# A change to a kernel

A Trainium2 kernel in Tile. Each change is traced through the code before it is run; then its result is given, and at the end why.

## The inputs

From the reference program:

~~~python
D_MODEL = 1024
BATCH = 1
SEQ = 256
DEPTH = 2
MEM_LEN = 256
N_MIXERS = 4
GROUP_WIDTH = D_MODEL // 4
MIX_WIDTH = N_MIXERS * GROUP_WIDTH
HEAD_DIM = 64
N_HEADS_GROUP = GROUP_WIDTH // HEAD_DIM
NORM_EPS = 1e-6
CONV_WIDTH = 4
LRU_BLOCKS = N_HEADS_GROUP
LRU_C = 8.0
SB_QBLOCK = 128
SSM_HEADS = N_HEADS_GROUP
SSM_HEAD_DIM = HEAD_DIM
SSM_INNER = SSM_HEADS * SSM_HEAD_DIM
SSM_NGROUPS = 2
SSM_STATE = 128
SSM_CHUNK = 128
SSM_CONV_CH = SSM_INNER + 2 * SSM_NGROUPS * SSM_STATE
MOBA_BLOCK = 256
MOBA_TOPK = 3
MOBA_QCHUNK = 32
ROPE_THETA = 10000.0
XATTN_HEADS = 4
XATTN_HEAD_DIM = D_MODEL // XATTN_HEADS
MOE_GROUPS = 4
MOE_EXPERTS_PER_GROUP = 4
MOE_EXPERTS = MOE_GROUPS * MOE_EXPERTS_PER_GROUP
MOE_TOPK = 2
MOE_FF = D_MODEL // 4
IN_SPLITS = (GROUP_WIDTH, GROUP_WIDTH, 3 * GROUP_WIDTH, SSM_INNER, SSM_CONV_CH, SSM_HEADS, 3 * GROUP_WIDTH)
IN_WIDTH = sum(IN_SPLITS)
kernel_name = 'hybrid_hymba_rglru_sb_ssd_moba_hmoe'
~~~

The reference program's inputs, by name, type and shape:

~~~text
x: float32 [1, 256, 1024]
mem: float32 [1, 256, 1024]
mix_norm_g: float32 [2, 1024]
w_in: float32 [2, 1024, 3076]
lru_conv_w: float32 [2, 4, 256]
lru_conv_b: float32 [2, 256]
lru_wr: float32 [2, 4, 64, 64]
lru_br: float32 [2, 256]
lru_wi: float32 [2, 4, 64, 64]
lru_bi: float32 [2, 256]
lru_lambda: float32 [2, 256]
ssm_conv_w: float32 [2, 4, 768]
ssm_conv_b: float32 [2, 768]
ssm_dt_bias: float32 [2, 4]
ssm_a_log: float32 [2, 4]
ssm_d: float32 [2, 4]
group_norm_g: float32 [2, 1024]
w_out: float32 [2, 1024, 1024]
xattn_norm_g: float32 [2, 1024]
mem_norm_g: float32 [2, 1024]
xattn_wq: float32 [2, 1024, 1024]
xattn_wkv: float32 [2, 1024, 2048]
xattn_wo: float32 [2, 1024, 1024]
ffn_norm_g: float32 [2, 1024]
router_group_w: float32 [2, 1024, 4]
router_group_b: float32 [2, 4]
router_expert_w: float32 [2, 1024, 16]
router_expert_b: float32 [2, 16]
expert_w1: float32 [2, 16, 1024, 256]
expert_w3: float32 [2, 16, 1024, 256]
expert_w2: float32 [2, 16, 256, 1024]
final_norm_g: float32 [1024]
~~~

## The kernel

This version passes the check below. Parts that the changes do not touch are left out, as marked.

~~~python
import math
from contextlib import ExitStack
import numpy as np
import concourse.bass as bass
from concourse import mybir
F32 = mybir.dt.float32
F32R = mybir.dt.float32r
I32 = mybir.dt.int32
AF = mybir.ActivationFunctionType
ALU = mybir.AluOpType
AX = mybir.AxisListType
ET = mybir.EngineType
PS = bass.MemoryType.PSUM
P = 128
D = 1024
T = 256
DEPTH = 2
NK = D // P
EPS = 1e-6
NE = 16
CAP = 64
NPAIR = NE // 2
NAMES = (["xs", "B", "C", "z", "lx", "lg", "bq", "bk", "mq", "mk", "mv"] + [f"o{g}" for g in range(4)]
         + [f"k{h}" for h in range(4)] + [f"v{h}" for h in range(4)] + [f"q{h}" for h in range(4)] + [f"wo{h}" for h in range(4)]
         + [f"e{e}{c}" for e in range(NE) for c in "abc"])
CHUNK = {n: i for i, n in enumerate(NAMES)}
NCHUNK = len(NAMES)
NV = 260
HL = 3
PRM = {}
_o = 0
for _n, _w in (("g_mix", 8), ("g_x", 8), ("g_mem", 8), ("g_ffn", 8), ("g_grp", 8), ("lcw", 8), ("lcb", 2), ("lbr", 2),
               ("lbi", 2), ("lam", 2), ("scw", 24), ("scb", 6), ("dsk", 2), ("dtb", 4), ("alog", 4), ("rb", 20),
               ("wr", 256), ("wi", 256), ("wrt", 160)):
    PRM[_n] = (_o, _o + _w)
    _o += _w
NPRM = _o
CST = {}
_o = 0
for _n, _w in (("ident", 128), ("gt", 128), ("ge", 128), ("lt", 128), ("le", 128), ("ones", 128), ("rot", 128), ("cos", 256),
               ("sin", 256), ("neg", 128), ("iota", 64), ("rank", 4)):
    CST[_n] = (_o, _o + _w)
    _o += _w
NCST = _o
def constants():
    c = np.zeros((P, NCST), np.float32)
    def put(n, v):
        c[:, CST[n][0]:CST[n][1]] = v
    p, f = np.arange(P)[:, None], np.arange(P)[None, :]
    put("ident", p == f)
    put("gt", p > f)
    put("ge", p >= f)
    put("lt", p < f)
    put("le", p <= f)
    put("ones", 1.0)
    rot = np.zeros((P, P), np.float32)
    for b in range(0, P, 64):
        for i in range(32):
            rot[b + 32 + i, b + i] = -1.0
            rot[b + i, b + 32 + i] = 1.0
    put("rot", rot)
    half = 32
    inv = np.power(np.float32(10000.0), -np.arange(half, dtype=np.float32) / np.float32(half)).astype(np.float32)
    ang = (np.arange(T, dtype=np.float32)[:, None] * inv[None, :]).astype(np.float32)
    put("cos", np.tile(np.cos(ang).T, (4, 1)))
    put("sin", np.tile(np.sin(ang).T, (4, 1)))
    put("neg", np.where(f > p, np.float32(-1e30), np.float32(0)))
    put("iota", np.broadcast_to(np.arange(1, 65, dtype=np.float32), (P, 64)))
    put("rank", np.broadcast_to(np.arange(4, 0, -1, dtype=np.float32), (P, 4)))
    return c
def body(tc, nc, a, dbg=None):
    V, A, G, TE = nc.vector, nc.scalar, nc.gpsimd, nc.tensor
    dbg = dbg or (lambda *x: None)
    def fb(ap):
        return ap.bitcast(F32)
    with ExitStack() as es:
        def pool(name, **kw):
            return es.enter_context(tc.tile_pool(name=name, **kw))
        cp = pool("const", bufs=1)
        sp = pool("state", bufs=1)
# ... lines 81 to 83 left out
        tp = pool("opT", bufs=1)
        kp = pool("scr", bufs=1)
        sm = pool("small", bufs=2)
        pp = pool("psum", bufs=8, space=PS)
        def ps():
            return pp.tile([P, 512], F32, name="ps", tag="ps")
        cst = cp.tile([P, NCST], F32, name="cst")
        nc.scalar.dma_start(cst, a["cst"])
        def C(n):
            return cst[:, CST[n][0]:CST[n][1]]
        ident = C("ident")
        half2 = cp.tile([P, 2], F32, name="half2")
        G.memset(half2, -0.5)
        tiny = cp.tile([P, 1], F32, name="tiny")
        G.memset(tiny, 1e-36)
        cnt = cp.tile([P, DEPTH, NE], F32, name="cnt")
        def run(rounds, dq):
            x = sp.tile([P, 2, D], F32, name="x")
            dq.dma_start(x, a["x"].rearrange("(b p) d -> p b d", p=P))
            last = []
            def after(ins, to):
                tc.add_manual_dep(ins.ins, to.ins.name, mybir.DependencyInfo(mybir.DependencyClass.NoSync, mybir.DependencyReason.DATA),
                                  reason="pieces in order")
            def big(tag):
                return kp.tile([P, 2048], F32, name=tag, tag=tag)
            def t2():
                return kp.tile([P, 2, T], F32, name="t2", tag="t2", bufs=8)
            def t1(n=256):
                return kp.tile([P, n], F32, name="t1", tag="t1", bufs=4)
            def chunk(l, n, into=None):
                w = wp.tile([P, NK * NV], F32, name="w", tag="w") if into is None else into
                if n == "bv":
                    dq.dma_start(w, a["wv"][l])
                else:
                    w = w[:, 0:2048]
                    dq.dma_start(w, a["ws"][l * NCHUNK + CHUNK[n]])
                return w
            def power(ms):
                r = sm.tile([P, 2], F32, name="rstd")
                G.tensor_tensor(r, ms, half2, op=ALU.pow)
                return r
            def norm(src, xn):
                ss = sm.tile([P, 2], F32, name="ss")
                A.activation(xn[:, 0, :], src[:, 0, :], AF.Square, accum_out=ss[:, 0:1])
                V.scalar_tensor_tensor(xn[:, 1, :], src[:, 1, :], 1.0, src[:, 1, :], op0=ALU.mult, op1=ALU.mult,
                                       accum_out=ss[:, 1:2])
                V.tensor_scalar(ss, ss, 1.0 / D, EPS, op0=ALU.mult, op1=ALU.add)
                r = power(ss)
                A.activation(xn[:, 0, :], src[:, 0, :], AF.Copy, scale=r[:, 0:1])
                V.tensor_scalar(xn[:, 1, :], src[:, 1, :], r[:, 1:2], None, op0=ALU.mult)
                return r
            def rows2(tag):
                return big(tag).rearrange("p (b d) -> p b d", b=2)
            def transposed(xn):
                for kk in range(NK // 2):
                    t = ps().rearrange("p (a t) -> p a t", a=2)
                    for i in range(2):
                        for b in range(2):
                            k = 2 * kk + i
                            TE.transpose(t[:, i, b * P:(b + 1) * P], xn[:, b, k * P:(k + 1) * P], ident)
                    for i in range(2):
                        yield 2 * kk + i, t[:, i, :]
            def split(hi, lo, src, scale=None):
                if scale is None:
                    return A.activation(hi, src, AF.Copy), V.tensor_tensor(lo, src, fb(hi), op=ALU.subtract)
                return (A.activation(hi, src, AF.Copy, scale=scale),
                        V.scalar_tensor_tensor(lo, src, scale, fb(hi), op0=ALU.mult, op1=ALU.subtract))
            def normT(src, g, h, tag):
                xn = rows2(tag)
                norm(src, xn)
                for k, t in transposed(xn):
                    split(h[0][:, k, :], h[1][:, k, :], t, g[:, k:k + 1])
                return h
            def opT():
                return tp.tile([P, NK, T], F32R, name="th"), tp.tile([P, NK, T], F32R, name="tl")
            def parts():
                return yp.tile([P, 2, T], F32R, name="yh"), yp.tile([P, 2, T], F32R, name="yl")
            def wsplit(w):
                n = w.shape[-1]
                wh = hp.tile([P, 2 * NV], F32R, name="wh", tag="wh")[:, 0:n]
                wl = hp.tile([P, 2 * NV], F32R, name="wl", tag="wl")[:, 0:n]
                for ins in split(wh, wl, w):
                    if len(last) >= HL:
                        after(ins, last[-HL])
                return wh, wl
            def proj_fm(w, h):
                o = ps().rearrange("p (a t) -> p a t", a=2)
                for c in range(4):
                    wh, wl = wsplit(w[:, c * 512:(c + 1) * 512])
                    for k in range(2):
                        kk = 2 * c + k
                        for j in range(2):
                            f = slice(k * 256 + j * P, k * 256 + (j + 1) * P)
                            first = kk == 0 and j == 0
                            TE.matmul(o[:, j, :], wh[:, f], h[0][:, kk, :], start=first, stop=False, skip_group_check=True)
                            TE.matmul(o[:, j, :], wh[:, f], h[1][:, kk, :], start=False, stop=False, skip_group_check=True)
                            mm = TE.matmul(o[:, j, :], wl[:, f], h[0][:, kk, :], start=False, stop=kk == NK - 1, skip_group_check=True)
                    last.append(mm)
                return o
            def proj_tm(w, n, h):
                if n > 256:
                    o = [ps()[:, 0:n] for _ in range(2)]
                else:
                    bank = ps()
                    o = [bank[:, 0:n], bank[:, n:2 * n]]
                for c in range(4):
                    wh, wl = wsplit(w[:, 2 * c * n:2 * (c + 1) * n])
                    for k in range(2):
                        kk = 2 * c + k
                        f = slice(k * n, (k + 1) * n)
                        for b in range(2):
                            t = slice(b * P, (b + 1) * P)
                            first = kk == 0 and (b == 0 or n > 256)
                            TE.matmul(o[b], h[0][:, kk, t], wh[:, f], start=first, stop=False, skip_group_check=True)
                            TE.matmul(o[b], h[0][:, kk, t], wl[:, f], start=False, stop=False, skip_group_check=True)
                            mm = TE.matmul(o[b], h[1][:, kk, t], wh[:, f], start=False, stop=kk == NK - 1, skip_group_check=True)
                    last.append(mm)
                return o
            def proj_out(w, y, r=None):
                for n in range(2):
                    o = [ps(), ps()]
                    for k in range(2):
                        p = 2 * n + k
                        wh, wl = wsplit(w[:, p * 512:(p + 1) * 512])
                        for b in range(2):
                            t = slice(b * P, (b + 1) * P)
                            TE.matmul(o[b], y[0][:, k, t], wh, start=k == 0, stop=False)
                            TE.matmul(o[b], y[0][:, k, t], wl, start=False, stop=False)
                            mm = TE.matmul(o[b], y[1][:, k, t], wh, start=False, stop=k == 1)
                        last.append(mm)
                    for b in range(2):
                        s = x[:, b, n * 512:(n + 1) * 512]
                        if r is None:
                            V.tensor_tensor(s, s, o[b], op=ALU.add)
                        else:
                            V.scalar_tensor_tensor(s, o[b], r[:, b:b + 1], s, op0=ALU.mult, op1=ALU.add)
            def log1p(out, e, n, name):
                d = sm.tile([P, n], F32, name=name + "d")
                V.tensor_scalar(d, e, 2.0, None, op0=ALU.add)
                r = sm.tile([P, n], F32, name=name + "r")
                V.reciprocal(r, d)
                s = sm.tile([P, n], F32, name=name + "s")
                V.tensor_tensor(s, e, r, op=ALU.mult)
                q = sm.tile([P, n], F32, name=name + "q")
                V.tensor_tensor(q, s, s, op=ALU.mult)
                h = sm.tile([P, n], F32, name=name + "h")
                V.tensor_scalar(h, q, 1.0 / 17, None, op0=ALU.mult)
                for k in (15, 13, 11, 9, 7, 5, 3):
                    V.scalar_tensor_tensor(h, h, 1.0 / k, q, op0=ALU.add, op1=ALU.mult)
                V.scalar_tensor_tensor(h, h, 1.0, s, op0=ALU.add, op1=ALU.mult)
                V.tensor_scalar(out, h, 2.0, None, op0=ALU.mult)
            prms = {}
            def params(l):
                prm = cp.tile([P, NPRM], F32, name="prm", bufs=2)
                G.dma_start(prm, a["prm"][l])
                prms[l] = prm
            def par(l, n):
                return prms[l][:, PRM[n][0]:PRM[n][1]]
            mems = {}
            def memory(l):
                m = rows2("bv")
                G.dma_start(m, a["mem"].rearrange("(b p) d -> p b d", p=P))
                mT = sp.tile([P, NK, T], F32R, name="mTh"), sp.tile([P, NK, T], F32R, name="mTl")
                mems[l] = dict(mT=normT(m, par(l, "g_mem"), mT, "OT"))
                mems[l]["k"] = sp.tile([P, NK, T], F32, name="kT")
                mems[l]["v"] = sp.tile([P, 2, D], F32, name="vm")
            def memory_key(l, h):
                o = proj_fm(chunk(l, f"k{h}"), mems[l]["mT"])
                A.copy(mems[l]["k"][:, 2 * h:2 * h + 2, :], o)
            def memory_value(l, h):
                o = proj_tm(chunk(l, f"v{h}"), 256, mems[l]["mT"])
                for b in range(2):
                    A.copy(mems[l]["v"][:, b, h * 256:(h + 1) * 256], o[b])
            def rows(h):
                return slice(64 * (h % 2), 64 * (h % 2) + 64)
            def at(h):
                return 2 * (h % 2) + h // 2
            def mixers(l, fill):
                def pr(n):
                    return par(l, n)
                prm = prms[l]
                sw2 = sm.tile([P, 30], F32, name="sw2")
                V.tensor_scalar(sw2, prm[:, PRM["scw"][0]:PRM["scb"][1]], 0.5, None, op0=ALU.mult)
                lb2 = sm.tile([P, 4], F32, name="lb2")
                V.tensor_scalar(lb2, prm[:, PRM["lbr"][0]:PRM["lbi"][1]], 0.5, None, op0=ALU.mult)
                c4 = sm.tile([P, 2], F32, name="c4")
                e2 = sm.tile([P, 2], F32, name="e2")
                A.activation(e2, pr("lam"), AF.Abs)
                A.activation(e2, e2, AF.Exp, scale=-1.0)
                log1p(c4, e2, 2, "lp")
                V.scalar_tensor_tensor(c4, pr("lam"), 0.0, c4, op0=ALU.min, op1=ALU.subtract)
                V.tensor_scalar(c4, c4, 4.0, None, op0=ALU.mult)
                negA = sm.tile([P, 4], F32, name="negA")
                A.activation(negA, pr("alog"), AF.Exp)
                V.tensor_scalar(negA, negA, -1.0, None, op0=ALU.mult)
                h = normT(x, pr("g_mix"), opT(), "xn")
                def conv(dst, o, w, b):
                    V.tensor_scalar(dst, o, w[:, 3:4], b, op0=ALU.mult, op1=ALU.add)
                    for s in (1, 2, 3):
                        V.scalar_tensor_tensor(dst[:, s:], o[:, :T - s], w[:, 3 - s:4 - s], dst[:, s:], op0=ALU.mult, op1=ALU.add)
                def group(gi, yg):
                    sq = t2()
                    A.activation(sq, yg, AF.Square)
                    o = ps()
                    for b in range(2):
                        for j in range(2):
                            TE.matmul(o[:, b:b + 1], sq[:, j, b * P:(b + 1) * P], C("ones")[:, 0:1], start=j == 0, stop=j == 1)
                    ms = sm.tile([P, 2], F32, name="gms")
                    V.tensor_scalar(ms, o[:, 0:2], 1.0 / T, EPS, op0=ALU.mult, op1=ALU.add)
                    r = power(ms)
                    y = parts()
                    for j in range(2):
                        k = 2 * gi + j
                        split(y[0][:, j, :], y[1][:, j, :], yg[:, j, :], pr("g_grp")[:, k:k + 1])
                    return y, r
                if l == 0:
                    fill(2)
                bv = big("bv")
                vb = bv[:, 1024:1536].rearrange("p (b f) -> p b f", b=2)
                vd = bv[:, 1536:2048].rearrange("p (b f) -> p b f", b=2)
                o = proj_tm(chunk(l, "bv"), NV, h)
                v = sm.tile([P, 2, 4], F32, name="dtv")
                for b in range(2):
                    V.tensor_tensor(v[:, b, :], o[b][:, 256:260], pr("dtb"), op=ALU.add)
                    A.copy(vb[:, b, :], o[b][:, 0:256])
                vf = v.rearrange("p b h -> p (b h)")
                e8 = sm.tile([P, 8], F32, name="e8")
                A.activation(e8, vf, AF.Abs)
                A.activation(e8, e8, AF.Exp, scale=-1.0)
                dt = sm.tile([P, 8], F32, name="dt")
                log1p(dt, e8, 8, "dp")
                V.scalar_tensor_tensor(dt, vf, 0.0, dt, op0=ALU.max, op1=ALU.add)
                Ac = sm.tile([P, 2, 4], F32, name="Ac")
                V.tensor_tensor(Ac, dt.rearrange("p (b h) -> p b h", b=2), negA[:, None, :].to_broadcast([P, 2, 4]), op=ALU.mult)
                Acf = Ac.rearrange("p b h -> p (b h)")
                bg = big("S")
                xbc = bg[:, 0:1536].rearrange("p (i t) -> p i t", i=6)
                Xc = bg[:, 1536:2048].rearrange("p (b h d) -> p b h d", b=2, h=4)
                for c, n in enumerate(("xs", "B", "C")):
                    o = proj_fm(chunk(l, n), h)
                    for j in range(2):
                        i = 2 * c + j
                        conv(xbc[:, i, :], o[:, j, :], sw2[:, 4 * i:4 * i + 4], sw2[:, 24 + i:25 + i])
                    sl = slice(2 * c, 2 * c + 2)
                    th = t2()
                    A.activation(th, xbc[:, sl, :], AF.Tanh)
                    V.scalar_tensor_tensor(xbc[:, sl, :], th, 1.0, xbc[:, sl, :], op0=ALU.add, op1=ALU.mult)
                xs, Bf, Cf = xbc[:, 0:2, :], xbc[:, 2:4, :], xbc[:, 4:6, :]
                bg = big("qT")
                LA = bg[:, 0:1024].rearrange("p (i t) -> p i t", i=8)
                L = bg[:, 1024:2048].rearrange("p (b h t) -> p b h t", b=2, h=4)
                V.tensor_tensor(LA, C("gt")[:, None, :].to_broadcast([P, 8, P]), Acf[:, :, None].to_broadcast([P, 8, P]), op=ALU.mult)
                for b in range(2):
                    o = ps().rearrange("p (h t) -> p h t", h=4)
# ... lines 338 to 345 left out
                CB = bg[:, 512:1024].rearrange("p (h t) -> p h t", h=4)
# ... lines 347 to 388 left out
                    V.scalar_tensor_tensor(yc[:, j, :], xs[:, j, :], pr("dsk")[:, j:j + 1], o[:, j, :], op0=ALU.mult, op1=ALU.add)
# ... lines 390 to 399 left out
                for j in range(2):
                    conv(xc[:, j, :], o[:, j, :], pr("lcw")[:, 4 * j:4 * j + 4], pr("lcb")[:, j:j + 1])
                for gi, (wn, dst) in enumerate((("wr", tr), ("wi", ti))):
                    o = ps().rearrange("p (a t) -> p a t", a=2)
                    for j in range(2):
                        TE.matmul(o[:, j, :], pr(wn)[:, j * P:(j + 1) * P], xc[:, j, :], start=True, stop=True)
                    for j in range(2):
                        A.activation(dst[:, j, :], o[:, j, :], AF.Tanh, scale=0.5, bias=lb2[:, 2 * gi + j:2 * gi + j + 1])
                V.scalar_tensor_tensor(xc, ti, 1.0, xc, op0=ALU.add, op1=ALU.mult)
                for j in range(2):
                    V.tensor_scalar(tr[:, j, :], tr[:, j, :], 1.0, c4[:, j:j + 1], op0=ALU.add, op1=ALU.mult)
                og = proj_fm(chunk(l, "lg"), h)
                ge = t2()
                A.activation(ge, og, AF.Square)
                V.tensor_scalar(ge, ge, 0.044715, 1.0, op0=ALU.mult, op1=ALU.add)
                V.tensor_tensor(ge, ge, og, op=ALU.mult)
                A.activation(ge, ge, AF.Tanh, scale=math.sqrt(2.0 / math.pi))
                V.scalar_tensor_tensor(ge, ge, 1.0, og, op0=ALU.add, op1=ALU.mult)
                A.activation(av, tr, AF.Exp)
# ... lines 419 to 436 left out
                SEG = ((0, 0), (1, 1), (0, 1))
# ... lines 438 to 468 left out
                def pv(w, vt):
                    o = ps().rearrange("p (j t) -> p j t", j=2)
                    for hd in range(4):
                        q = rows(hd)
                        f = slice(64 * hd, 64 * hd + 64)
                        TE.matmul(o[q, hd // 2, 0:P], vt[:, 0, f], w[:, 0, at(hd), :], start=True, stop=True)
                        TE.matmul(o[q, hd // 2, P:], vt[:, 0, f], w[:, 2, at(hd), :], start=True, stop=False)
                        TE.matmul(o[q, hd // 2, P:], vt[:, 1, f], w[:, 1, at(hd), :], start=False, stop=True)
                    return o
# ... lines 478 to 513 left out
                nm = sm.tile([P, 8], F32, name="nm")
                V.tensor_reduce(nm[:, 0:4], s0, axis=AX.X, op=ALU.max, negate=True)
                V.tensor_reduce(nm[:, 4:8], s1, axis=AX.X, op=ALU.max, negate=True)
                su = sm.tile([P, 8], F32, name="su")
# ... lines 518 to 535 left out
                dbg(f"yd{l}", yd)
                proj_out(chunk(l, "o1"), *group(1, yb))
                fill(1)
                proj_out(chunk(l, "o3"), *group(3, yd))
                fill(3 if l == 0 else 1)
            def attend(l):
                kT, vm = mems[l]["k"], mems[l]["v"]
                h = normT(x, par(l, "g_x"), opT(), "xn")
                ys = []
                for hd in range(4):
                    qT = t2()
                    A.activation(qT, proj_fm(chunk(l, f"q{hd}"), h), AF.Copy, scale=1.0 / 16)
                    o = ps().rearrange("p (b t) -> p b t", b=2)
                    for b in range(2):
                        for c in range(2):
                            TE.matmul(o[:, b, :], qT[:, c, b * P:(b + 1) * P], kT[:, 2 * hd + c, :], start=c == 0, stop=c == 1)
                    nm = sm.tile([P, 2], F32, name="xnm")
                    V.tensor_reduce(nm, o, axis=AX.X, op=ALU.max, negate=True)
                    su = sm.tile([P, 2], F32, name="xsu")
                    p = t2()
                    for b in range(2):
                        A.activation(p[:, b, :], o[:, b, :], AF.Exp, bias=nm[:, b:b + 1], accum_out=su[:, b:b + 1])
                    V.reciprocal(su, su)
                    for b in range(2):
                        V.tensor_scalar(p[:, b, :], p[:, b, :], su[:, b:b + 1], None, op0=ALU.mult)
                    o = ps().rearrange("p (m t) -> p m t", m=2)
                    for mb in range(2):
                        for b in range(2):
                            TE.transpose(o[:, mb, b * P:(b + 1) * P], p[:, b, mb * P:(mb + 1) * P], ident)
                    pT = t2()
                    V.tensor_copy(pT, o)
                    o = ps().rearrange("p (c t) -> p c t", c=2)
                    for c in range(2):
                        for mb in range(2):
                            f = hd * 256 + c * P
                            TE.matmul(o[:, c, :], vm[:, mb, f:f + P], pT[:, mb, :], start=mb == 0, stop=mb == 1)
                    y = parts()
                    split(y[0], y[1], o)
                    ys.append(y)
                    if hd:
                        proj_out(chunk(l, f"wo{hd - 1}"), ys[hd - 1])
                proj_out(chunk(l, "wo3"), ys[3])
            def route(l):
# ... lines 579 to 592 left out
                lg = sm.tile([P, 2, 20], F32, name="lg")
                for b in range(2):
                    V.scalar_tensor_tensor(lg[:, b, :], o[:, b * 20:(b + 1) * 20], r[:, b:b + 1], par(l, "rb"), op0=ALU.mult, op1=ALU.add)
                dbg(f"lg{l}", lg)
                n4 = [0]
                def bc(t):
                    return t[:, :, :, None].to_broadcast([P, 2, t.shape[2], 4])
                def argmax(src, ng):
                    n4[0] += 1
                    nm = f"am{n4[0]}"
                    mx = sm.tile([P, 2, ng], F32, name=nm + "mx")
                    V.tensor_reduce(mx, src, axis=AX.X, op=ALU.max)
                    eq = sm.tile([P, 2, ng, 4], F32, name=nm + "eq")
                    V.tensor_tensor(eq, src, bc(mx), op=ALU.is_equal)
                    V.tensor_tensor(eq, eq, C("rank")[:, None, None, :].to_broadcast([P, 2, ng, 4]), op=ALU.mult)
                    km = sm.tile([P, 2, ng], F32, name=nm + "km")
                    V.tensor_reduce(km, eq, axis=AX.X, op=ALU.max)
                    V.tensor_tensor(eq, eq, bc(km), op=ALU.is_equal)
                    return eq, mx
# ... lines 612 to 614 left out
                le2 = sm.tile([P, 2, 4, 4], F32, name="le2")
# ... lines 616 to 619 left out
                asg = sm.tile([P, 2, NE], F32, name="asg")
# ... lines 621 to 627 left out
                pos = sm.tile([P, 2, NE], F32, name="pos")
                V.scalar_tensor_tensor(pos, o[:, :2 * NE].rearrange("p (b e) -> p b e", b=2), 1.0, asg, op0=ALU.add, op1=ALU.mult)
                nh = tp.tile([P, 2, D], F32R, name="nh", tag="th")
                nl = tp.tile([P, 2, D], F32R, name="nl", tag="tl")
                for b in range(2):
                    split(nh[:, b, :], nl[:, b, :], xn[:, b, :])
                dg = sm.tile([P, 2, 4], F32, name="dg")
                V.tensor_tensor(dg, lg[:, :, 0:4], mg.to_broadcast([P, 2, 4]), op=ALU.subtract)
                A.activation(dg, dg, AF.Exp)
                pg = sm.tile([P, 2, 1], F32, name="pg")
# ... lines 638 to 640 left out
                w1 = sm.tile([P, 2, 4], F32, name="w1")
# ... lines 642 to 650 left out
                cm = sm.tile([P, 2, NE, 2], F32R, name="cm")
# ... lines 652 to 659 left out
            def experts(l, rnd, extras, nh, nl, pos, cm):
                gf = par(l, "g_ffn")
                if rnd:
                    sh = sm.tile([P, 2, NE], F32, name="sh")
                    V.tensor_scalar(sh, pos, float(-CAP * rnd), None, op0=ALU.add)
                else:
                    sh = pos
                S, XT = [], []
                for qr in range(4):
                    s = yp.tile([P, 2, 4, CAP], F32R, name="S", tag=("yh", "yl")[qr % 2])
                    V.tensor_tensor(s, C("iota")[:, None, None, :].to_broadcast([P, 2, 4, CAP]),
                                    sh[:, :, 4 * qr:4 * qr + 4, None].to_broadcast([P, 2, 4, CAP]), op=ALU.is_equal)
                    s = s.rearrange("p b e c -> p b (e c)")
                    S.append(s)
                    Xa = big(("S", "OT", "xn", "qT")[qr]).rearrange("p (k s) -> p k s", k=NK)
                    for kk in range(NK // 2):
                        o = ps().rearrange("p (a t) -> p a t", a=2)
                        for i in range(2):
                            k = 2 * kk + i
                            for n, (b, src) in enumerate(((0, nh), (0, nl), (1, nh), (1, nl))):
                                TE.matmul(o[:, i, :], src[:, b, k * P:(k + 1) * P], s[:, b, :],
                                          start=n == 0 and i == 0, stop=n == 3, skip_group_check=True)
                        A.activation(Xa[:, 2 * kk, :], o[:, 0, :], AF.Copy, scale=gf[:, 2 * kk:2 * kk + 1])
                        V.tensor_scalar(Xa[:, 2 * kk + 1, :], o[:, 1, :], gf[:, 2 * kk + 1:2 * kk + 2], None, op0=ALU.mult)
                    XT.append(Xa)
                j = 0
                acc = [[ps() for _ in range(2)] for _ in range(2)]
                for q in range(NPAIR):
                    Xa, sq = XT[q // 2], S[q // 2]
                    f = (q % 2) * P
                    ws = [[], []]
                    for c in "abc":
                        for s in range(2):
                            u = j % (6 + len(extras)) - 6
                            ws[s].append(chunk(l, f"e{2 * q + s}{c}", big(extras[u]) if u >= 0 else None))
                            j += 1
                    o = ps()
                    for k in range(NK):
                        for s in range(2):
                            w = ws[s][k // 4][:, (k % 4) * 512:(k % 4 + 1) * 512]
                            TE.matmul(o[s * 64:(s + 1) * 64, :], Xa[:, k, f + s * 64:f + s * 64 + 64], w, start=k == 0, stop=k == NK - 1)
                    u = ps()
                    for b in range(2):
                        TE.transpose(u[:, b * P:(b + 1) * P], fb(sq[:, b, f:f + P]), ident)
                    OT = yp.tile([P, T], F32R, name="OT", tag="ot")
# ... lines 705 to 709 left out
                    cs = sm.tile([P, 1], F32, name="cs")
# ... lines 711 to 722 left out
                    for n in range(2):
# ... lines 724 to 729 left out
                        for b in range(2):
                            for src in (yh, yl):
                                mm = TE.matmul(acc[b][n], OT[:, b * P:(b + 1) * P], src,
                                               start=q == 0 and src is yh, stop=q == NPAIR - 1 and src is yl)
                        last.append(mm)
                for b in range(2):
                    for n in range(2):
                        s = x[:, b, n * 512:(n + 1) * 512]
                        V.tensor_tensor(s, s, acc[b][n], op=ALU.add)
            params(0)
            memory(0)
            kv = [(l, n, h) for l in range(DEPTH) for n in "kv" for h in range(4)]
            def fill(n):
                for _ in range(n):
                    l, n, h = kv.pop(0)
                    (memory_key if n == "k" else memory_value)(l, h)
            for l in range(DEPTH):
                mixers(l, fill)
                dbg(f"x1_{l}", x)
                attend(l)
                dbg(f"x2_{l}", x)
                nxt = l + 1 < DEPTH
                if nxt:
                    params(l + 1)
                    memory(l + 1)
                routed = route(l)
                if nxt:
                    fill(4)
                for rnd in range(rounds):
                    experts(l, rnd, ["bv"], *routed)
                dbg(f"x3_{l}", x)
            xn = rows2("xn")
            norm(x, xn)
            fg = sm.tile([P, NK], F32, name="fg")
            dq.dma_start(fg, a["fng"])
            dia = big("qT").rearrange("p (k f) -> p k f", k=16)[:, 0:NK, :]
            V.tensor_tensor(dia, ident[:, None, :].to_broadcast([P, NK, P]), fg[:, :, None].to_broadcast([P, NK, P]), op=ALU.mult)
            for n in range(2):
# ... lines 768 to 774 left out
        most = cp.tile([1, 1], F32, name="most")
        V.tensor_reduce(most, cnt[0:1].rearrange("p l e -> p (l e)"), axis=AX.X, op=ALU.max)
        over = cp.tile([1, 1], I32, name="over")
        V.tensor_scalar(over, most, float(CAP), None, op0=ALU.is_gt)
# ... lines 779 to 781 left out
def pack(inputs):
    def col(v):
        return v.reshape(-1, P).T
    def fm(w):
        return w.reshape(NK, P, -1).transpose(1, 0, 2).reshape(P, -1)
    def tm(w):
        return [w[c * 512:(c + 1) * 512].reshape(4, P, 512).transpose(1, 0, 2).reshape(P, 2048) for c in range(2)]
    def rows(w):
        return w.reshape(2, P, 2, 512).transpose(1, 2, 0, 3).reshape(P, 2048)
    f = {k: np.asarray(v) for k, v in inputs.items()}
    ws = np.empty((DEPTH * NCHUNK, P, 2048), np.float32)
    wv = np.empty((DEPTH, P, NK * NV), np.float32)
    prm = np.zeros((DEPTH, P, NPRM), np.float32)
    for l in range(DEPTH):
        w, kv = f["w_in"][l], f["xattn_wkv"][l]
        ch = {}
        for n, c in (("xs", 1536), ("B", 1792), ("C", 2048), ("z", 1280), ("lx", 0), ("lg", 256), ("bq", 512), ("bk", 768),
                     ("mq", 2308), ("mk", 2564), ("mv", 2820)):
            ch[n] = fm(w[:, c:c + 256])
        wv[l] = fm(np.concatenate([w[:, 1024:1280], w[:, 2304:2308]], axis=1))
        for h in range(4):
            c = slice(h * 256, (h + 1) * 256)
# ... lines 804 to 808 left out
        for e in range(NE):
            ch[f"e{e}a"], ch[f"e{e}b"] = tm(np.concatenate([f["expert_w1"][l, e], f["expert_w3"][l, e]], axis=1))
            ch[f"e{e}c"] = rows(f["expert_w2"][l, e])
        for n, c in ch.items():
            ws[l * NCHUNK + CHUNK[n]] = c
        def put(n, v):
            prm[l][:, PRM[n][0]:PRM[n][1]] = v
        put("g_mix", col(f["mix_norm_g"][l]))
        put("g_x", col(f["xattn_norm_g"][l]))
        put("g_mem", col(f["mem_norm_g"][l]))
        put("g_ffn", col(f["ffn_norm_g"][l]))
        put("g_grp", col(f["group_norm_g"][l]))
        put("lcw", f["lru_conv_w"][l].reshape(4, 2, P).transpose(2, 1, 0).reshape(P, 8))
        put("lcb", col(f["lru_conv_b"][l]))
        put("lbr", col(f["lru_br"][l]))
# ... lines 824 to 831 left out
        for n, k in (("wr", "lru_wr"), ("wi", "lru_wi")):
            bd = np.zeros((P, 2, P), np.float32)
            for h in range(4):
                s = slice(64 * (h % 2), 64 * (h % 2) + 64)
                bd[s, h // 2, s] = f[k][l, h]
            put(n, bd.reshape(P, 256))
        put("wrt", fm(np.concatenate([f["router_group_w"][l], f["router_expert_w"][l]], axis=1)))
    return {
        "x": f["x"].reshape(T, D), "mem": f["mem"].reshape(T, D), "ws": ws, "wv": wv, "prm": prm,
        "fng": col(f["final_norm_g"]), "cst": constants(),
    }
def kernel(**inputs):
    import concourse.bacc as bacc
    import concourse.tile as tile
    from concourse.bass_utils import run_bass_kernel_spmd
    nc = bacc.Bacc("TRN2", target_bir_lowering=False, num_devices=1)
    arrays, a = {}, {}
    for name, v in pack(inputs).items():
        arrays[f"in_{name}"] = np.ascontiguousarray(v)
        a[name] = nc.dram_tensor(f"in_{name}", v.shape, F32, kind="ExternalInput").ap()
    a["out"] = nc.dram_tensor("out_y", (T, D), F32, kind="ExternalOutput").ap()
    with tile.TileContext(nc) as tc:
        body(tc, nc, a)
    r = run_bass_kernel_spmd(nc, [arrays], core_ids=[0])
    return r.results[0]["out_y"].reshape(1, T, D)
~~~

## The check

Each version is built for the chip and then run in the instruction-level simulator with its race detector on. The run must end, and the outputs must be finite and agree with the reference within bounds. A version can fail by a data race, a semaphore race, a deadlock, NaN or inf, wrong values, a read of memory that it has not written, or a refusal by the build. The simulator fills memory that was never written with NaN and refuses most reads of bytes that still belong to an earlier tile. Tile gives a tile its slot at its first write; tiles of one tag take their slots in the order in which the code first writes them, while other ready work may be reordered; a deadlock over slots is found when the kernel is built.

## Change 1, to the kernel above

~~~diff
--- before.py
+++ after.py
@@ -30,11 +30,12 @@
 PRM = {}
 _o = 0
 for _n, _w in (("g_mix", 8), ("g_x", 8), ("g_mem", 8), ("g_ffn", 8), ("g_grp", 8), ("lcw", 8), ("lcb", 2), ("lbr", 2),
-               ("lbi", 2), ("lam", 2), ("scw", 24), ("scb", 6), ("dsk", 2), ("dtb", 4), ("alog", 4), ("rb", 20),
-               ("wr", 256), ("wi", 256), ("wrt", 160)):
+               ("lbi", 2), ("lam", 2), ("scw", 24), ("scb", 6), ("dsk", 2), ("dtb", 4), ("alog", 4), ("rb", 20)):
     PRM[_n] = (_o, _o + _w)
     _o += _w
 NPRM = _o
+PW = {"wr": (0, 256), "wi": (256, 512), "wrt": (512, 672)}
+NPW = 672
 CST = {}
 _o = 0
 for _n, _w in (("ident", 128), ("gt", 128), ("ge", 128), ("lt", 128), ("le", 128), ("ones", 128), ("rot", 128), ("cos", 256),
@@ -88,7 +89,6 @@
         def ps():
             return pp.tile([P, 512], F32, name="ps", tag="ps")
         cst = cp.tile([P, NCST], F32, name="cst")
-        nc.scalar.dma_start(cst, a["cst"])
         def C(n):
             return cst[:, CST[n][0]:CST[n][1]]
         ident = C("ident")
@@ -99,7 +99,10 @@
         cnt = cp.tile([P, DEPTH, NE], F32, name="cnt")
         def run(rounds, dq):
             x = sp.tile([P, 2, D], F32, name="x")
-            dq.dma_start(x, a["x"].rearrange("(b p) d -> p b d", p=P))
+            for b in range(2):
+                dq.dma_start(x[:, b, :], a["x"][b * P:(b + 1) * P, :])
+            if rounds == 1:
+                dq.dma_start(cst, a["cst"])
             last = []
             def after(ins, to):
                 tc.add_manual_dep(ins.ins, to.ins.name, mybir.DependencyInfo(mybir.DependencyClass.NoSync, mybir.DependencyReason.DATA),
@@ -232,25 +235,45 @@
                     V.scalar_tensor_tensor(h, h, 1.0 / k, q, op0=ALU.add, op1=ALU.mult)
                 V.scalar_tensor_tensor(h, h, 1.0, s, op0=ALU.add, op1=ALU.mult)
                 V.tensor_scalar(out, h, 2.0, None, op0=ALU.mult)
-            prms = {}
-            def params(l):
-                prm = cp.tile([P, NPRM], F32, name="prm", bufs=2)
-                G.dma_start(prm, a["prm"][l])
-                prms[l] = prm
+            prm = cp.tile([P, DEPTH, NPRM], F32, name="prm")
+            dq.dma_start(prm, a["prm"].rearrange("l p n -> p l n"))
+            pws = {}
+            def weights(l):
+                pws[l] = cp.tile([P, NPW], F32, name="pw")
+                dq.dma_start(pws[l], a["pw"][l])
             def par(l, n):
-                return prms[l][:, PRM[n][0]:PRM[n][1]]
+                if n in PW:
+                    return pws[l][:, PW[n][0]:PW[n][1]]
+                return prm[:, l, PRM[n][0]:PRM[n][1]]
+            sw2 = sm.tile([P, DEPTH, 30], F32, name="sw2")
+            V.tensor_scalar(sw2, prm[:, :, PRM["scw"][0]:PRM["scb"][1]], 0.5, None, op0=ALU.mult)
+            lb2 = sm.tile([P, DEPTH, 4], F32, name="lb2")
+            V.tensor_scalar(lb2, prm[:, :, PRM["lbr"][0]:PRM["lbi"][1]], 0.5, None, op0=ALU.mult)
+            lam = prm[:, :, PRM["lam"][0]:PRM["lam"][1]]
+            c4 = sm.tile([P, DEPTH, 2], F32, name="c4")
+            e2 = sm.tile([P, DEPTH, 2], F32, name="e2")
+            A.activation(e2, lam, AF.Abs)
+            A.activation(e2, e2, AF.Exp, scale=-1.0)
+            log1p(c4.rearrange("p l n -> p (l n)"), e2.rearrange("p l n -> p (l n)"), 2 * DEPTH, "lp")
+            V.scalar_tensor_tensor(c4, lam, 0.0, c4, op0=ALU.min, op1=ALU.subtract)
+            V.tensor_scalar(c4, c4, 4.0, None, op0=ALU.mult)
+            negA = sm.tile([P, DEPTH, 4], F32, name="negA")
+            A.activation(negA, prm[:, :, PRM["alog"][0]:PRM["alog"][1]], AF.Exp)
+            V.tensor_scalar(negA, negA, -1.0, None, op0=ALU.mult)
             mems = {}
             def memory(l):
-                m = rows2("bv")
-                G.dma_start(m, a["mem"].rearrange("(b p) d -> p b d", p=P))
+                m = rows2("xn")
+                dq.dma_start(m, a["mem"].rearrange("(b p) d -> p b d", p=P))
                 mT = sp.tile([P, NK, T], F32R, name="mTh"), sp.tile([P, NK, T], F32R, name="mTl")
                 mems[l] = dict(mT=normT(m, par(l, "g_mem"), mT, "OT"))
-                mems[l]["k"] = sp.tile([P, NK, T], F32, name="kT")
-                mems[l]["v"] = sp.tile([P, 2, D], F32, name="vm")
             def memory_key(l, h):
+                if h == 0:
+                    mems[l]["k"] = sp.tile([P, NK, T], F32, name="kT")
                 o = proj_fm(chunk(l, f"k{h}"), mems[l]["mT"])
                 A.copy(mems[l]["k"][:, 2 * h:2 * h + 2, :], o)
             def memory_value(l, h):
+                if h == 0:
+                    mems[l]["v"] = sp.tile([P, 2, D], F32, name="vm")
                 o = proj_tm(chunk(l, f"v{h}"), 256, mems[l]["mT"])
                 for b in range(2):
                     A.copy(mems[l]["v"][:, b, h * 256:(h + 1) * 256], o[b])
@@ -261,21 +284,6 @@
             def mixers(l, fill):
                 def pr(n):
                     return par(l, n)
-                prm = prms[l]
-                sw2 = sm.tile([P, 30], F32, name="sw2")
-                V.tensor_scalar(sw2, prm[:, PRM["scw"][0]:PRM["scb"][1]], 0.5, None, op0=ALU.mult)
-                lb2 = sm.tile([P, 4], F32, name="lb2")
-                V.tensor_scalar(lb2, prm[:, PRM["lbr"][0]:PRM["lbi"][1]], 0.5, None, op0=ALU.mult)
-                c4 = sm.tile([P, 2], F32, name="c4")
-                e2 = sm.tile([P, 2], F32, name="e2")
-                A.activation(e2, pr("lam"), AF.Abs)
-                A.activation(e2, e2, AF.Exp, scale=-1.0)
-                log1p(c4, e2, 2, "lp")
-                V.scalar_tensor_tensor(c4, pr("lam"), 0.0, c4, op0=ALU.min, op1=ALU.subtract)
-                V.tensor_scalar(c4, c4, 4.0, None, op0=ALU.mult)
-                negA = sm.tile([P, 4], F32, name="negA")
-                A.activation(negA, pr("alog"), AF.Exp)
-                V.tensor_scalar(negA, negA, -1.0, None, op0=ALU.mult)
                 h = normT(x, pr("g_mix"), opT(), "xn")
                 def conv(dst, o, w, b):
                     V.tensor_scalar(dst, o, w[:, 3:4], b, op0=ALU.mult, op1=ALU.add)
@@ -296,15 +304,13 @@
                         k = 2 * gi + j
                         split(y[0][:, j, :], y[1][:, j, :], yg[:, j, :], pr("g_grp")[:, k:k + 1])
                     return y, r
-                if l == 0:
-                    fill(2)
                 bv = big("bv")
                 vb = bv[:, 1024:1536].rearrange("p (b f) -> p b f", b=2)
                 vd = bv[:, 1536:2048].rearrange("p (b f) -> p b f", b=2)
                 o = proj_tm(chunk(l, "bv"), NV, h)
                 v = sm.tile([P, 2, 4], F32, name="dtv")
                 for b in range(2):
-                    V.tensor_tensor(v[:, b, :], o[b][:, 256:260], pr("dtb"), op=ALU.add)
+                    V.tensor_tensor(v[:, b, :], o[b][:, 256:260], par(l, "dtb"), op=ALU.add)
                     A.copy(vb[:, b, :], o[b][:, 0:256])
                 vf = v.rearrange("p b h -> p (b h)")
                 e8 = sm.tile([P, 8], F32, name="e8")
@@ -314,7 +320,7 @@
                 log1p(dt, e8, 8, "dp")
                 V.scalar_tensor_tensor(dt, vf, 0.0, dt, op0=ALU.max, op1=ALU.add)
                 Ac = sm.tile([P, 2, 4], F32, name="Ac")
-                V.tensor_tensor(Ac, dt.rearrange("p (b h) -> p b h", b=2), negA[:, None, :].to_broadcast([P, 2, 4]), op=ALU.mult)
+                V.tensor_tensor(Ac, dt.rearrange("p (b h) -> p b h", b=2), negA[:, l, None, :].to_broadcast([P, 2, 4]), op=ALU.mult)
                 Acf = Ac.rearrange("p b h -> p (b h)")
                 bg = big("S")
                 xbc = bg[:, 0:1536].rearrange("p (i t) -> p i t", i=6)
@@ -323,11 +329,13 @@
                     o = proj_fm(chunk(l, n), h)
                     for j in range(2):
                         i = 2 * c + j
-                        conv(xbc[:, i, :], o[:, j, :], sw2[:, 4 * i:4 * i + 4], sw2[:, 24 + i:25 + i])
+                        conv(xbc[:, i, :], o[:, j, :], sw2[:, l, 4 * i:4 * i + 4], sw2[:, l, 24 + i:25 + i])
                     sl = slice(2 * c, 2 * c + 2)
                     th = t2()
                     A.activation(th, xbc[:, sl, :], AF.Tanh)
                     V.scalar_tensor_tensor(xbc[:, sl, :], th, 1.0, xbc[:, sl, :], op0=ALU.add, op1=ALU.mult)
+                if l == 0:
+                    memory(0)
                 xs, Bf, Cf = xbc[:, 0:2, :], xbc[:, 2:4, :], xbc[:, 4:6, :]
                 bg = big("qT")
                 LA = bg[:, 0:1024].rearrange("p (i t) -> p i t", i=8)
@@ -404,10 +412,10 @@
                     for j in range(2):
                         TE.matmul(o[:, j, :], pr(wn)[:, j * P:(j + 1) * P], xc[:, j, :], start=True, stop=True)
                     for j in range(2):
-                        A.activation(dst[:, j, :], o[:, j, :], AF.Tanh, scale=0.5, bias=lb2[:, 2 * gi + j:2 * gi + j + 1])
+                        A.activation(dst[:, j, :], o[:, j, :], AF.Tanh, scale=0.5, bias=lb2[:, l, 2 * gi + j:2 * gi + j + 1])
                 V.scalar_tensor_tensor(xc, ti, 1.0, xc, op0=ALU.add, op1=ALU.mult)
                 for j in range(2):
-                    V.tensor_scalar(tr[:, j, :], tr[:, j, :], 1.0, c4[:, j:j + 1], op0=ALU.add, op1=ALU.mult)
+                    V.tensor_scalar(tr[:, j, :], tr[:, j, :], 1.0, c4[:, l, j:j + 1], op0=ALU.add, op1=ALU.mult)
                 og = proj_fm(chunk(l, "lg"), h)
                 ge = t2()
                 A.activation(ge, og, AF.Square)
@@ -537,7 +545,7 @@
                 proj_out(chunk(l, "o1"), *group(1, yb))
                 fill(1)
                 proj_out(chunk(l, "o3"), *group(3, yd))
-                fill(3 if l == 0 else 1)
+                fill(sum(k[0] == l for k in kv))
             def attend(l):
                 kT, vm = mems[l]["k"], mems[l]["v"]
                 h = normT(x, par(l, "g_x"), opT(), "xn")
@@ -665,13 +673,13 @@
                 else:
                     sh = pos
                 S, XT = [], []
-                for qr in range(4):
+                def gather(qr):
                     s = yp.tile([P, 2, 4, CAP], F32R, name="S", tag=("yh", "yl")[qr % 2])
                     V.tensor_tensor(s, C("iota")[:, None, None, :].to_broadcast([P, 2, 4, CAP]),
                                     sh[:, :, 4 * qr:4 * qr + 4, None].to_broadcast([P, 2, 4, CAP]), op=ALU.is_equal)
                     s = s.rearrange("p b e c -> p b (e c)")
                     S.append(s)
-                    Xa = big(("S", "OT", "xn", "qT")[qr]).rearrange("p (k s) -> p k s", k=NK)
+                    Xa = big(("S", "OT")[qr % 2]).rearrange("p (k s) -> p k s", k=NK)
                     for kk in range(NK // 2):
                         o = ps().rearrange("p (a t) -> p a t", a=2)
                         for i in range(2):
@@ -682,6 +690,8 @@
                         A.activation(Xa[:, 2 * kk, :], o[:, 0, :], AF.Copy, scale=gf[:, 2 * kk:2 * kk + 1])
                         V.tensor_scalar(Xa[:, 2 * kk + 1, :], o[:, 1, :], gf[:, 2 * kk + 1:2 * kk + 2], None, op0=ALU.mult)
                     XT.append(Xa)
+                gather(0)
+                gather(1)
                 j = 0
                 acc = [[ps() for _ in range(2)] for _ in range(2)]
                 for q in range(NPAIR):
@@ -691,7 +701,8 @@
                     for c in "abc":
                         for s in range(2):
                             u = j % (6 + len(extras)) - 6
-                            ws[s].append(chunk(l, f"e{2 * q + s}{c}", big(extras[u]) if u >= 0 else None))
+                            into = extras[u][0].tile([P, 2048], F32, name=extras[u][1], tag=extras[u][1]) if u >= 0 else None
+                            ws[s].append(chunk(l, f"e{2 * q + s}{c}", into))
                             j += 1
                     o = ps()
                     for k in range(NK):
@@ -732,12 +743,13 @@
                                 mm = TE.matmul(acc[b][n], OT[:, b * P:(b + 1) * P], src,
                                                start=q == 0 and src is yh, stop=q == NPAIR - 1 and src is yl)
                         last.append(mm)
+                    if q % 2 and q < 5:
+                        gather(q // 2 + 2)
                 for b in range(2):
                     for n in range(2):
                         s = x[:, b, n * 512:(n + 1) * 512]
                         V.tensor_tensor(s, s, acc[b][n], op=ALU.add)
-            params(0)
-            memory(0)
+            weights(0)
             kv = [(l, n, h) for l in range(DEPTH) for n in "kv" for h in range(4)]
             def fill(n):
                 for _ in range(n):
@@ -750,13 +762,14 @@
                 dbg(f"x2_{l}", x)
                 nxt = l + 1 < DEPTH
                 if nxt:
-                    params(l + 1)
                     memory(l + 1)
                 routed = route(l)
                 if nxt:
-                    fill(4)
+                    fill(2)
                 for rnd in range(rounds):
-                    experts(l, rnd, ["bv"], *routed)
+                    experts(l, rnd, [(kp, "bv"), (kp, "qT"), (kp, "xn")] + [(sp, t) for t in (("vm",) if nxt else ("vm", "kT", "mTh", "mTl"))], *routed)
+                if nxt:
+                    weights(l + 1)
                 dbg(f"x3_{l}", x)
             xn = rows2("xn")
             norm(x, xn)
@@ -792,6 +805,7 @@
     ws = np.empty((DEPTH * NCHUNK, P, 2048), np.float32)
     wv = np.empty((DEPTH, P, NK * NV), np.float32)
     prm = np.zeros((DEPTH, P, NPRM), np.float32)
+    pw = np.zeros((DEPTH, P, NPW), np.float32)
     for l in range(DEPTH):
         w, kv = f["w_in"][l], f["xattn_wkv"][l]
         ch = {}
@@ -812,7 +826,10 @@
         for n, c in ch.items():
             ws[l * NCHUNK + CHUNK[n]] = c
         def put(n, v):
-            prm[l][:, PRM[n][0]:PRM[n][1]] = v
+            if n in PW:
+                pw[l][:, PW[n][0]:PW[n][1]] = v
+            else:
+                prm[l][:, PRM[n][0]:PRM[n][1]] = v
         put("g_mix", col(f["mix_norm_g"][l]))
         put("g_x", col(f["xattn_norm_g"][l]))
         put("g_mem", col(f["mem_norm_g"][l]))
@@ -837,7 +854,7 @@
             put(n, bd.reshape(P, 256))
         put("wrt", fm(np.concatenate([f["router_group_w"][l], f["router_expert_w"][l]], axis=1)))
     return {
-        "x": f["x"].reshape(T, D), "mem": f["mem"].reshape(T, D), "ws": ws, "wv": wv, "prm": prm,
+        "x": f["x"].reshape(T, D), "mem": f["mem"].reshape(T, D), "ws": ws, "wv": wv, "prm": prm, "pw": pw,
         "fng": col(f["final_norm_g"]), "cst": constants(),
     }
 def kernel(**inputs):
@@ -850,7 +867,7 @@
         arrays[f"in_{name}"] = np.ascontiguousarray(v)
         a[name] = nc.dram_tensor(f"in_{name}", v.shape, F32, kind="ExternalInput").ap()
     a["out"] = nc.dram_tensor("out_y", (T, D), F32, kind="ExternalOutput").ap()
-    with tile.TileContext(nc) as tc:
+    with tile.TileContext(nc, schedule_with_timeline_sim=True) as tc:
         body(tc, nc, a)
     r = run_bass_kernel_spmd(nc, [arrays], core_ids=[0])
     return r.results[0]["out_y"].reshape(1, T, D)
~~~

### Trace

1. Hunks in order.
 - `PRM` loses `wr`, `wi`, `wrt`; `PW` holds them with `NPW = 672`.
 - The `cst` load moves into `run` on `dq`, under `if rounds == 1`; `x` loads as two halves.
 - One `prm` tile [P, DEPTH, NPRM] replaces two; `pw` is a one-slot tile in `cp`; `sw2`, `lb2`, `c4`, `negA` cover both layers.
 - `memory` stages in tag `xn` instead of `bv`, on `dq`; `kT` and `vm` are created at `h == 0`.
 - `mixers` drops `fill(2)`, calls `memory(0)` after the conv loop, indexes by `l`, and ends with `fill(sum(...))`.
 - `experts` turns the gather loop into `gather(qr)` over tags `S` and `OT`, with later gathers inside the `q` loop.
 - `extras` become (pool, tag) pairs over `bv`, `qT`, `xn`, `vm`, and for the last layer `kT`, `mTh`, `mTl`.
 - `fill(4)` becomes `fill(2)`; `weights(l + 1)` follows the experts.
 - `pack` splits `prm` and `pw`; `TileContext` gets `schedule_with_timeline_sim=True`.

2. Parameter offsets. The five gains end at 40, `lcw` 48, `lcb` 50, `lbr` 52, `lbi` 54, `lam` 56, `scw` 80, `scb` 86, `dsk` 88, `dtb` 92, `alog` 96, `rb` 116. The slice `scw[0]:scb[1]` is 56:86, 30 wide, matching `sw2`'s [P, 2, 30]. The slice `lbr[0]:lbi[1]` is 50:54, 4 wide. In `PW`, 256 + 256 + 160 = 672, and `wrt` packs 8 × 20 = 160 columns. `put` tests `n in PW` with the same key as `par`, so `pr("wr")` reads what `pw[l][:, 0:256]` stored. The loader in `kernel` walks every key of `pack`, so `a["pw"]` exists.

3. Is anything read before it is written? `dq.dma_start(prm, a["prm"].rearrange("l p n -> p l n"))` fills both layers, and the host array starts as zeros. `sw2`, `lb2`, `c4`, `negA` follow it in program order. `weights(0)` stands before the layer loop, ahead of the `wr`, `wi` reads in `mixers`. `cst` is loaded before `transposed` uses `ident`. The lines that call `run` are left out; the printed guard loads `cst` in a call with `rounds == 1`, and `body` reads no constant before `run`. That the first call is such a one is not printed, though `most` and `over` are computed after it and the name `rounds` fits one base pass.

4. Shapes of the hoisted arithmetic. `log1p` gets [P, 4] views of contiguous `c4` and `e2` with n = 2·DEPTH = 4, and its temporaries are [P, 4]. `V.scalar_tensor_tensor(c4, lam, 0.0, c4, ...)` has all three at [P, 2, 2]; `lam` has row step 116 elements, an ordinary free-dimension step. `negA[:, l, None, :]` becomes [P, 1, 4], broadcast to [P, 2, 4] as `Ac` needs. `c4[:, l, j:j + 1]` and `lb2[:, l, ...]` are [P, 1], the per-partition form that the Trainium skill's VectorE page allows as a scalar operand. These tiles are created once per run in `sm`, whose two slots suffice.

5. Does `memory(0)` inside `mixers` collide with a live tile? At that point `S` holds `xbc`, `bv` holds `vb`, and `th`/`tl` hold `h`. `xn` was last read by the transposes of `normT(x, ...)`, all before. `memory` takes `xn` for `m`, then `OT` for the normalized copy, four PSUM tiles in turn, and `mTh`/`mTl` in `sp`. No printed line between the start of `mixers` and here writes `OT`, and nothing is left out in that range. Both `xn` and `OT` are done with when `memory(0)` returns.

6. Count of fills. `kv` has 16 entries, eight per layer. In the old text layer 0 ran 2 + m + 3 and layer 1 ran 4 + m + 1, where m counts the single fills; eight each gives m = 3, of which one is printed. Now layer 0 runs 3 and then `sum(k[0] == 0)` = 5. Layer 1 runs 2 by `fill(2)`, 3, then 3. No fill of layer 0 can pop a layer 1 entry. Every single fill comes after `memory(0)`, because the range before it is printed whole and its only fill is removed. `attend` finds `mems[l]["k"]` and `mems[l]["v"]` complete.

7. Slots in `sp`. `memory(1)` rewrites `mTh`/`mTl` after all layer 0 keys and values are projected. `memory_key(1, 0)` takes the `kT` slot in `fill(2)`, after `attend(0)` read the old one. During `experts(0)` the extras take only `vm` from `sp`; the live `kT` and `mTh`/`mTl` of layer 1 stay out of the list through `if nxt`. `memory_value(1, 0)` then creates `vm` in `mixers(1)`, after those weights. Had `vm` still been created in `memory(1)`, its creation would sit before the weights; creation moved to `h == 0`, so the order is clean. In `experts(1)` all four are dead after `attend(1)`. Tag names: `nh` with `tag="th"` shares with `name="th"`, so a bare name serves as tag; sizes are 2048 fp32 each.

8. The weight cycle. For layer 0, `j % 10 - 6`: j = 0..5 go to `wp`; 6, 7, 8, 9 give u = 0..3, that is `bv`, `qT`, `xn`, `vm`; j = 10 is `wp` again. For layer 1 the period is 13, with u up to 6 and seven entries. One pair uses six consecutive j, so no slot repeats inside a pair; the last is j = 47, u = 1 for layer 0 and u = 2 for layer 1. Do `qT` and `xn` have another user inside the loop? Before, `XT[3]` and `XT[2]` held them through q = 7 and q = 5, so an unseen user in the early trips would already have blocked.

9. Gathers. `gather(0)` and `gather(1)` fill `S` and `OT`. q = 0, 1 read `XT[0]`; at the end of q = 1, `q // 2 + 2` = 2 puts `XT[2]` into `S`, whose last reader was the q = 1 matmul. q = 3 gives `gather(3)` into `OT`, last read at q = 3. q = 5 fails `q < 5`, q = 7 likewise. `XT[2]` is needed at q = 4, `XT[3]` at q = 6: present in both. The selector tiles alternate `yh`, `yl`; S[0] is dead when S[2] is written, so demand on `yp` falls. `nh` and `nl` in `tp` live to q = 3, with no new `th` until `mixers(1)`.

10. Can the moved gathers deadlock on PSUM? The four `acc` banks are first written in q = 0 and stay; four remain. A gather bank is drained by one ScalarE and one VectorE instruction, which wait for the gather's own matmuls and for the `S` or `OT` slot, freed by matmuls whose own banks come earlier in the tag's order. No later instruction frees an earlier need. Gather banks differ from `acc` banks, so `start` in a gather clears bits of its own bank only, as the PSUM page of the Trainium skill bounds the zero region to one bank.

11. `pw` has one slot. Its layer 0 readers are `wr`, `wi` in `mixers` and, in a partly unseen `route`, `wrt`; `weights(1)` stands after the experts. Layer 1's first use is in `mixers(1)`.

12. Space. Two `prm` of 788 × 4 B were 6304 B; now 2 × 116 × 4 + 672 × 4 = 3616 B. The doubled small tiles add under 1 KiB. No growth.

13. The tail. `rows2("xn")` and `big("qT")` wait for weight tiles in those tags; readers precede. The new `TileContext` argument changes scheduling; the printed lines do not show its effect, while dependencies remain tracked.

14. Weighing. No fault stands. The riskiest new access is weights written into `vm` and `kT`, closed by `if nxt` together with creation at `h == 0`. Residual doubt lies in the scheduling argument and the unseen lines of `mixers` that might name the old per-layer `prm`. The forecast is a pass.

Verdict before the run: it passes the check (chance of passing: 83 in 100).

### Result

The version passed the check.

## Why change 1 passed

A near version deadlocked:

~~~text
DeadlockException: Deadlock detected!
Tile pw_3767 (needed by I-3768, InstDMACopy from kernel.py::243) is waiting for a slot of tag 'pw' (without tag= or offset=, a tile's tag is its name) of pool 'const' (bufs=1); all of that tag's slots are held by pw_126.
Tile bv_510 (needed by I-511, InstDMACopy from kernel.py::266) is waiting for a slot of tag 'bv' (without tag= or offset=, a tile's tag is its name) of pool 'scr' (bufs=1); all of that tag's slots are held by bv_175.
[cut]
~~~

From that version to this one:

~~~diff
--- before.py
+++ after.py
@@ -263,5 +263,5 @@
             mems = {}
             def memory(l):
-                m = rows2("bv")
+                m = rows2("xn")
                 dq.dma_start(m, a["mem"].rearrange("(b p) d -> p b d", p=P))
                 mT = sp.tile([P, NK, T], F32R, name="mTh"), sp.tile([P, NK, T], F32R, name="mTl")
@@ -546,5 +546,5 @@
                 fill(1)
                 proj_out(chunk(l, "o3"), *group(3, yd))
-                fill(3 if l == 0 else 2)
+                fill(sum(k[0] == l for k in kv))
             def attend(l):
                 kT, vm = mems[l]["k"], mems[l]["v"]
@@ -674,5 +674,5 @@
                     sh = pos
                 S, XT = [], []
-                for qr in range(4):
+                def gather(qr):
                     s = yp.tile([P, 2, 4, CAP], F32R, name="S", tag=("yh", "yl")[qr % 2])
                     V.tensor_tensor(s, C("iota")[:, None, None, :].to_broadcast([P, 2, 4, CAP]),
@@ -691,4 +691,6 @@
                         V.tensor_scalar(Xa[:, 2 * kk + 1, :], o[:, 1, :], gf[:, 2 * kk + 1:2 * kk + 2], None, op0=ALU.mult)
                     XT.append(Xa)
+                gather(0)
+                gather(1)
                 j = 0
                 acc = [[ps() for _ in range(2)] for _ in range(2)]
@@ -742,4 +744,6 @@
                                                start=q == 0 and src is yh, stop=q == NPAIR - 1 and src is yl)
                         last.append(mm)
+                    if q % 2 and q < 5:
+                        gather(q // 2 + 2)
                 for b in range(2):
                     for n in range(2):
~~~

The place most easily broken is `memory(0)`, which this change moves from before `mixers` into it, after the conv loop. There `bv = big("bv")` already holds `vb`, written by `A.copy(vb[:, b, :], o[b][:, 0:256])`, and `big` takes its tags from the `scr` pool, whose `bufs=1` leaves each of them one slot. The lines that read this tile further on are left out; the message shows that its slot is still held.

The near version staged the memory rows with `m = rows2("bv")` at that point. Its message names this wait: `bv_510`, needed by a DMA copy, waits for tag `bv`, "all of that tag's slots are held by bv_175". Whatever needs that copy, or a slot that its users must take first, stops too; the wait of `pw_3767` on `pw_126` is likely a consequence, since the layer 0 readers of `pw` come later in `mixers` and `route`.

The line that removes this wait is `m = rows2("xn")`. Tag `xn` was last read by the transposes of `normT(x, pr("g_mix"), opT(), "xn")`, before the conv loop, so its slot comes free without any later instruction. `OT`, the other scratch of `memory`, has no earlier user in that range. The other differing lines repair faults that the printed part of the message does not name. With `for qr in range(4)` and `("S", "OT")[qr % 2]`, the third gather needs tag `S` before any matmul of the `q` loop has read `XT[0]`. With three single fills, `fill(3 if l == 0 else 2)` leaves only six of layer 0's eight entries projected before `attend(0)`. The rule, one slot per tag, so that a new tile waits while an older one holds it, comes from the code's `bufs=1` and the message.

On a chip. No chip run of this version is shown, and a pass in the simulator leaves that open.

The trace in hindsight. The forecast was right. Step 5 decided it: it lists `bv` as holding `vb` and finds `xn` and `OT` free when `memory(0)` runs.

Recounted, step 8's numbers hold: j = 6 to 9 give those four tags, and j = 47 gives u = 1 and, with period 13, u = 2. Steps 7 and 14 credit the creation of `vm` at `h == 0` with too much: a tile gets its slot at its first write, which comes after the layer 0 weights wherever the tile is created. 

Step 6's m = 3 is inferred from the 16 entries, with one single fill printed. Step 3's first call with `rounds == 1` and step 11's `wrt` reader rest on left-out lines. The result settles those doubts and the scheduling argument for the checker.

To carry over. When a block that stages data through a shared one-slot tag is moved into the middle of other work, list which tags hold live tiles at the new place and check that the block's tags are not among them.
